# A change to a kernel

A Trainium2 kernel in raw Bass. Each change is traced through the code before it is run; then its result is given, and at the end why.

## The inputs

From the reference program:

~~~python
D_MODEL = 1024
BATCH = 1
SEQ = 256
DEPTH = 2
DEC_BATCH = 8
DEC_SEQ = 8
PAST_LEN = 2048
PAGE_SIZE = 128
MIX_WIDTH = D_MODEL
A_WIDTH = MIX_WIDTH // 2
B_WIDTH = MIX_WIDTH - A_WIDTH
CHUNK_A = 128
A_HEADS = 4
A_HEAD_DIM = A_WIDTH // A_HEADS
B_EXPAND = 128
B_HEADS = B_WIDTH // B_EXPAND
B_DK = B_EXPAND
B_DV = B_WIDTH // B_HEADS
B_QK = B_HEADS * B_DK
CHUNK_B = 64
IN_COLS = 2 * A_WIDTH + 2 * B_QK + 2 * B_WIDTH
SPLITS = [A_WIDTH, 2 * A_WIDTH, 2 * A_WIDTH + B_QK, 2 * A_WIDTH + 2 * B_QK, 2 * A_WIDTH + 2 * B_QK + B_WIDTH]
D_FF = 2816
N_EXPERTS = 8
TOP_K = 2
N_DENSE = (DEPTH + 1) // 2
N_MOE = DEPTH // 2
ALPHA = (2.0 * DEPTH) ** 0.25
BETA = (8.0 * DEPTH) ** -0.25
LN_EPS = 1e-5
RMS_EPS = 1e-6
kernel_name = "hymba_gmlp_hgrn2_deepnorm_adaln_moe_step"
_drawn_inputs = setup_inputs
def setup_inputs(seed: int = 0) -> dict:
    key = jax.random.key(seed)
    ks = jax.random.split(key, 32)
    def nrm(k, shape, scale):
        return jax.random.normal(k, shape, jnp.float32) * scale
    d = D_MODEL
    gate_offset = jnp.concatenate([jnp.zeros((2 * d,), jnp.float32), jnp.ones((d,), jnp.float32),
                                   jnp.zeros((2 * d,), jnp.float32), jnp.ones((d,), jnp.float32)])
    return {
        'x_prompt': nrm(ks[0], (BATCH, SEQ, d), 1.0),
        'x_sample': nrm(ks[1], (DEC_BATCH, DEC_SEQ, d), 1.0),
        'state_hgrn': nrm(ks[2], (DEPTH, DEC_BATCH, B_HEADS, B_DK, B_DV), 0.5),
        'c_prompt': nrm(ks[3], (BATCH, d), 1.0),
        'c_sample': nrm(ks[4], (DEC_BATCH, d), 1.0),
        'w_ada': nrm(ks[5], (DEPTH, d, 6 * d), 0.2 * d ** -0.5),
        'b_ada': nrm(ks[6], (DEPTH, 6 * d), 0.02) + gate_offset,
        'w_in': nrm(ks[7], (DEPTH, d, IN_COLS), d ** -0.5),
        'w_out': nrm(ks[8], (DEPTH, MIX_WIDTH, d), BETA * MIX_WIDTH ** -0.5),
        'a_ln_w': 1.0 + nrm(ks[9], (DEPTH, A_WIDTH), 0.02),
        'a_ln_b': nrm(ks[10], (DEPTH, A_WIDTH), 0.02),
        'a_ws': nrm(ks[11], (DEPTH, A_HEADS, CHUNK_A, CHUNK_A), CHUNK_A ** -0.5),
        'a_bs': 1.0 + nrm(ks[12], (DEPTH, A_HEADS, CHUNK_A), 0.02),
        'lb_logits': nrm(ks[13], (DEPTH, B_QK), 0.5),
        'b_norm_w': 1.0 + nrm(ks[14], (DEPTH, B_DV), 0.02),
        'ln1_w': 1.0 + nrm(ks[15], (DEPTH, d), 0.02),
        'ln1_b': nrm(ks[16], (DEPTH, d), 0.02),
        'ln2_w': 1.0 + nrm(ks[17], (DEPTH, d), 0.02),
        'ln2_b': nrm(ks[18], (DEPTH, d), 0.02),
        'w_ff_gate': nrm(ks[19], (N_DENSE, d, D_FF), d ** -0.5),
        'w_ff_up': nrm(ks[20], (N_DENSE, d, D_FF), d ** -0.5),
        'w_ff_down': nrm(ks[21], (N_DENSE, D_FF, d), BETA * D_FF ** -0.5),
        'w_router': nrm(ks[22], (N_MOE, d, N_EXPERTS), d ** -0.5),
        'e_gate': nrm(ks[23], (N_MOE, N_EXPERTS, d, D_FF), d ** -0.5),
        'e_up': nrm(ks[24], (N_MOE, N_EXPERTS, d, D_FF), d ** -0.5),
        'e_down': nrm(ks[25], (N_MOE, N_EXPERTS, D_FF, d), BETA * D_FF ** -0.5),
    }
def setup_inputs(seed=0):
    import zlib
    import numpy as np
    out = dict(_drawn_inputs(seed))
    spreads = {}
    factors = {'a_ln_w': 8.018, 'a_ln_b': 8.204, 'a_bs': 4.836, 'b_norm_w': 6.038}
    for name, (base, spread) in spreads.items():
        noise = np.random.default_rng([zlib.crc32(name.encode()), seed]).standard_normal(out[name].shape)
        drawn = base * np.exp(spread * noise) if base else spread * noise
        out[name] = __import__('jax').numpy.asarray(drawn.astype(out[name].dtype))
    for name, factor in factors.items():
        out[name] = (out[name] * factor).astype(out[name].dtype)
    return out
~~~

## The kernel

This version passes the check below. Parts that the changes do not touch are left out, as marked.

~~~python
from contextlib import ExitStack
import concourse.bass as bass
from concourse import mybir
ALU = mybir.AluOpType
ACT = mybir.ActivationFunctionType
AX = mybir.AxisListType
F32 = mybir.dt.float32
F32R = mybir.dt.float32r
I32 = mybir.dt.int32
P = 128
class Signal:
    def __init__(self, sem, per=1, base=0):
        self.sem, self.per, self.base = sem, per, base
    def at(self, turn, i=0):
        return turn * self.per + (self.base + i + 1)
def hybrid_trunk(nc, x_prompt, x_sample, state_hgrn, c_prompt, c_sample, w_ada, b_ada, w_in, w_out,
# ... lines 17 to 19 left out
    D = x_prompt.shape[2]
# ... lines 21 to 23 left out
    T = TP + TS
    DEPTH = w_ada.shape[0]
    KD = D // P
    H = a_ws.shape[1]
    AW = H * P
    NE = w_router.shape[2]
    DFF = w_ff_gate.shape[2]
# ... lines 31 to 35 left out
    NT = len(TILES)
    CW = 256
    SLOT = KD * CW
    NFC = DFF // CW
# ... lines 40 to 42 left out
    WIN_ORDER = [6, 7, 4, 5, 8, 9, 2, 3, 0, 1, 10, 11]
# ... lines 44 to 47 left out
    RAW, SPL = 4, 3
# ... lines 49 to 52 left out
    MOE_ORDER = [("gate", 0), ("up", 0)]
# ... lines 54 to 56 left out
    NMC = len(MOE_ORDER)
# ... lines 58 to 66 left out
    for n, key in enumerate(stream):
# ... lines 68 to 72 left out
    NSPLIT = len(split_index)
    SKIP = -NMC % (RAW * SPL)
    assert (NMC + SKIP) % RAW == 0 and NMC % SPL == 0
    MOE_RAW0 = len(stream)
    with ExitStack() as ctx:
        def sb(name, shape, dt=F32, c=ctx):
            return c.enter_context(nc.sbuf_tensor(name, shape, dt))
        def signal(name, per=1, base=0):
            return Signal(ctx.enter_context(nc.semaphore(name)), per, base)
        raw = sb("raw_ring", [P, RAW, SLOT])
        w_hi = sb("w_hi", [P, SPL, SLOT], F32R)
        w_lo = sb("w_lo", [P, SPL, SLOT], F32R)
# ... lines 85 to 87 left out
        ident = sb("ident", [P, P])
        ones = sb("ones", [P, P])
        before = sb("before", [P, P])
# ... lines 91 to 116 left out
            S = sb("S", [P, H, T], c=c1)
# ... lines 118 to 131 left out
        with ExitStack() as c2:
            hf = sb("hf", [P, KD, T], c=c2)
            accT = sb("accT", [P, KD, T], c=c2)
            tok_hi = sb("tok_hi", [P, NT, D], F32R, c=c2)
            tok_lo = sb("tok_lo", [P, NT, D], F32R, c=c2)
            G = sb("G", [P, NT, NE, P], F32R, c=c2)
            GT = sb("GT", [P, NE, T], F32R, c=c2)
            y_hi = sb("y_hi", [P, D], F32R, c=c2)
            y_lo = sb("y_lo", [P, D], F32R, c=c2)
            sil = sb("sil", [P, 2 * T], c=c2)
            aa = sb("aa", [P, 2 * T], c=c2)
# ... lines 143 to 145 left out
            wslot = sb("wslot", [P, NE], c=c2)
            cnt = sb("cnt", [P, 16], c=c2)
            rounds_i = sb("rounds_i", [P, 1], I32, c=c2)
            yf = hf[:, 0:4, :].rearrange("p k t -> p (k t)")[:, 0:D]
            xg_hi, xg_lo = (a[:].rearrange("p k t -> p (k t)")[:, 0:KD * P].rearrange("p (k t) -> p k t", k=KD)
                            for a in (act_hi, act_lo))
            aT_hi, aT_lo = (a[:].rearrange("p k t -> p (k t)")[:, KD * P:KD * P + 2 * P]
# ... lines 153 to 159 left out
        bank = [ctx.enter_context(nc.psum_tensor(f"bank{i}", [P, 512], F32)) for i in range(8)]
# ... lines 161 to 168 left out
        raw_in = [signal(f"raw_in{i}") for i in range(RAW)]
        hi_ready = signal("hi_ready")
        lo_ready = signal("lo_ready")
# ... lines 172 to 245 left out
        GT_mm = signal("GT_mm", NE)
        GT_read = signal("GT_read", NE)
        wsl_mm = signal("wsl_mm")
        wsl_ready = signal("wsl_ready")
        gx_mm = signal("gx_mm", 2)
        xg_hi_ready = signal("xg_hi_ready", 2)
        xg_lo_ready = signal("xg_lo_ready", 2)
        eg_mm = signal("eg_mm", NFC)
        eg_read = signal("eg_read", NFC)
        eu_mm = signal("eu_mm", NFC)
        ea_ready = signal("ea_ready", NFC)
        eT_mm = signal("eT_mm", NFC)
        ea_hi = signal("ea_hi", NFC)
        ea_lo = signal("ea_lo", NFC)
        ed_mm = signal("ed_mm", NFC)
# ... lines 261 to 264 left out
        sc_read = signal("sc_read", KD, base=1)
# ... lines 266 to 283 left out
        def slot_as(buf, s, kind):
            if kind == "down":
                return buf[:, s, :].rearrange("p (j n) -> p j n", n=D)
            return buf[:, s, :].rearrange("p (k n) -> p k n", n=CW)
        def moe_raw(j):
            step = SKIP + j
            s = (MOE_RAW0 + step) % RAW
            use = sum(1 for i in range(j) if (MOE_RAW0 + SKIP + i) % RAW == s)
            per = sum(1 for i in range(NMC) if (MOE_RAW0 + SKIP + i) % RAW == s)
            return s, use, per
        RAW_USES = [sum(1 for n in range(MOE_RAW0) if n % RAW == s) for s in range(RAW)]
        @block.sync
        def _(sp):
# ... lines 297 to 306 left out
            for n, key in enumerate(stream):
                if n >= RAW:
# ... lines 309 to 311 left out
                    else:
                        sp.wait_ge(lo_ready.sem, split_index[old] + 1)
                sp.dma_start(slot_as(raw, n % RAW, key[0]), chunk_source(*key)).then_inc(raw_in[n % RAW].sem, 16)
            sp.wait_ge(rounds_ready.sem, 1)
            rounds = sp.value_load(rounds_i[0:1, 0:1], min_val=1, max_val=NT)
            with sp.Fori(0, rounds) as rd:
                with sp.Fori(0, NE) as e:
                    it = sp.snap(rd * NE + e)
                    for j, (kind, c) in enumerate(MOE_ORDER):
# ... lines 321 to 325 left out
                        sp.wait_ge(lo_ready.sem, it * NMC + (NSPLIT + old + 1))
# ... lines 327 to 329 left out
                        sp.dma_start(slot_as(raw, s, kind), w).then_inc(raw_in[s].sem, 16)
# ... lines 331 to 402 left out
        def loaded(eng, n):
            eng.wait_ge(raw_in[n % RAW].sem, 16 * (n // RAW + 1))
        def chunk_end(key):
            kind, l, c = key
            if kind == "win":
                w = WIN_ORDER.index(c)
                tiles = sum(NT if WIN_ORDER[v] // 2 in (1, 4) else 2 for v in range(w + 1))
                return proj.sem, proj.at(l, tiles - 1)
            if kind == "wout":
                return wo_mm.sem, wo_mm.at(l, 2 * c + 1)
            if kind == "gate":
                return g_mm.sem, g_mm.at(c, 1)
            if kind == "up":
                return u_mm.sem, u_mm.at(c, 1)
            return d_mm.sem, d_mm.at(c, KD - 1)
        def moe_end(j, it):
            kind, c = MOE_ORDER[j]
            s_ = {"gate": eg_mm, "up": eu_mm, "down": ed_mm}[kind]
            return s_.sem, s_.at(it, c)
# ... lines 422 to 427 stand in the diff
        def _(pe):
            def split_mm(out, xh, xl, wh, wl, start, stop, w_moves=False):
                if w_moves:
                    pe.matmul(out, xh, wh, start=start, stop=False)
                    pe.matmul(out, xh, wl, start=False, stop=False)
                    return pe.matmul(out, xl, wh, start=False, stop=stop)
                pe.matmul(out, wh, xh, start=start, stop=False)
                pe.matmul(out, wh, xl, start=False, stop=False)
                return pe.matmul(out, wl, xh, start=False, stop=stop)
            def ada(l, c):
                n = stream.index(("ada", l, c))
                loaded(pe, n)
# ... lines 440 to 445 left out
                w = slot_as(raw, n % RAW, "ada")
# ... lines 447 to 452 left out
            def split_chunk(key):
                i = split_index[key]
                pe.wait_ge(lo_ready.sem, i + 1)
                return [slot_as(b, i % SPL, key[0]) for b in (w_hi, w_lo)]
            n_proj = [0]
            def win(l, w):
                wh, wl = split_chunk(("win", l, WIN_ORDER[w]))
# ... lines 460 to 462 left out
                for m in range(NT if tok else 2):
# ... lines 464 to 466 left out
                    for kk in range(KD):
# ... lines 468 to 471 left out
                        else:
                            cols = slice(m * P, (m + 1) * P)
# ... lines 474 to 518 left out
            for l in range(DEPTH):
# ... lines 520 to 605 left out
                for c in range(NWO):
                    wh, wl = split_chunk(("wout", l, c))
                    for m in range(2):
# ... lines 609 to 611 left out
                        cols = slice(m * P, (m + 1) * P)
# ... lines 613 to 619 left out
                if l == 0:
                    for kind, c in FFN_ORDER:
                        wh, wl = split_chunk((kind, 0, c))
# ... lines 623 to 636 left out
                        done, read, b0 = (g_mm, g_read, 1) if kind == "gate" else (u_mm, a_ready, 3)
                        for m in range(2):
                            if c:
                                pe.wait_ge(read.sem, read.at(c - 1, m))
# ... lines 641 to 644 left out
                            last.then_inc(done.sem, 1)
                    layer_norm(l, 1)
            pe.wait_ge(h_ready.sem, h_ready.at(DEPTH - 1, 3))
            for t, t0, n in VTILES:
                for kk in range(KD):
                    last = pe.matmul(bank[5][0:n, t * NE:(t + 1) * NE], hf[:, kk, t0:t0 + n], w_rt[:, kk, :],
# ... lines 651 to 653 left out
            for t, t0, n in VTILES:
                for half in range(2):
                    if i >= 4:
                        pe.wait_ge(h2_lo.sem, i - 3)
                    for kk in range(4):
                        last = pe.transpose(bank[1 + i % 4][0:n, kk * P:(kk + 1) * P], hf[:, 4 * half + kk, t0:t0 + n],
                                            ident[:])
# ... lines 661 to 663 left out
            for t, t0, n in VTILES:
                for u in range(t):
                    pe.matmul(bank[6][0:n, t * NE:(t + 1) * NE], ones[:, 0:n], sel[:, u, :], start=(u == 0), stop=False)
                pe.matmul(bank[6][0:n, t * NE:(t + 1) * NE], before[0:n, 0:n], sel[0:n, t, :], start=(t == 0), stop=True)
            for t, t0, n in VTILES:
                last = pe.matmul(bank[6][:, NT * NE:(NT + 1) * NE], ones[0:n, :], sel[0:n, t, :],
# ... lines 670 to 672 left out
            pe.wait_ge(rounds_ready.sem, 1)
            rounds = pe.value_load(rounds_i[0:1, 0:1], min_val=1, max_val=NT)
            with pe.Fori(0, rounds) as rd:
                pe.wait_ge(G_ready.sem, G_ready.at(rd))
                for e in range(NE):
                    if e >= 2:
                        pe.wait_ge(GT_read.sem, GT_read.at(rd, e - 2))
                    for t, t0, n in VTILES:
                        last = pe.transpose(bank[3 + e % 2][:, t0:t0 + n], G[0:n, t, e, :].bitcast(F32), ident[0:n, 0:n])
                    last.then_inc(GT_mm.sem, 1)
                for e in range(NE):
                    for t, t0, n in VTILES:
# ... lines 685 to 748 stand in the diff
            for t, t0, n in VTILES:
                for half in range(2):
                    if i >= 4:
                        pe.wait_ge(out_read.sem, i - 3)
                    for kk in range(4):
                        last = pe.transpose(bank[1 + i % 4][0:n, kk * P:(kk + 1) * P], xT[:, 4 * half + kk, t0:t0 + n],
                                            ident[:])
                    last.then_inc(out_T.sem, 1)
                    i += 1
        @block.scalar
        def _(act):
            links = [0]
# ... lines 761 to 764 left out
            done = [0]
            def make_hi(upto):
                while done[0] <= min(upto, NSPLIT - 1):
                    i = done[0]
                    loaded(act, stream.index(split_keys[i]))
                    if i >= SPL:
                        act.wait_ge(*chunk_end(split_keys[i - SPL]))
                    act.activation(w_hi[:, i % SPL, :], raw[:, place[split_keys[i]], :], ACT.Copy).then_inc(hi_ready.sem, 1)
                    done[0] += 1
            def halves(src, ready, ready_at, sig, sig_l, dst):
                for a in range(2):
                    act.wait_ge(ready.sem, ready_at(a))
                    act.activation(dst[:, 4 * a:4 * a + 4, :], src[:, 4 * a:4 * a + 4, :], ACT.Copy).then_inc(sig.sem, 1)
            def layer_norm(l, i):
                act.wait_ge(mean_mm.sem, mean_mm.at(l, i))
                act.activation(nmean[:], bank[7][:, 0:T], ACT.Copy, scale=-1.0 / D).then_inc(mean_ready.sem, 1)
# ... lines 781 to 789 left out
            act.activation(crow[:], crow[:], ACT.Silu).then_inc(crow_silu.sem, 1)
# ... lines 791 to 793 left out
            for l in range(DEPTH):
                halves(hmix, h_ready, lambda a: h_ready.at(l, a), h_hi, l, act_hi)
                base = split_index[("win", l, WIN_ORDER[0])]
                for w in range(NWIN):
# ... lines 798 to 813 left out
                    if w == 1:
                        act.wait_ge(ws_T.sem, ws_T.at(l, 0))
                        act.activation(wsT[:].rearrange("p h t -> p (h t)"), bank[7][:, :], ACT.Copy).then_inc(ws_read.sem, 1)
# ... lines 817 to 832 left out
                for t, t0, n in VTILES:
                    act.wait_ge(kd_T.sem, kd_T.at(l, t))
                    act.activation(kd[0:n, t, :], bank[3 + t][0:n, :], ACT.Copy).then_inc(kd_ready.sem, 1)
                act.wait_ge(sp_mm.sem, sp_mm.at(l, 0))
                act.activation(stp[:].rearrange("p h v -> p (h v)"), bank[6][:, :], ACT.Copy).then_inc(sp_ready.sem, 1)
                act.wait_ge(mx_read.sem, mx_read.at(l, 2))
                act.activation(act_hi[:, 0:H, :], ug[:, 0:H, :], ACT.Copy).then_inc(mix_hi.sem, 1)
                for h in range(H):
                    act.wait_ge(o_mm.sem, o_mm.at(l, h))
                    act.activation(Z[:, h, :], bank[1 + h % 2][:, 0:T], ACT.Copy)
# ... lines 843 to 847 left out
                act.activation(act_hi[:, H:2 * H, :], ug[:, H:2 * H, :], ACT.Copy).then_inc(mix_hi.sem, 1)
# ... lines 849 to 852 left out
                if l == 0:
                    at = {key: split_index[(key[0], 0, key[1])] for key in FFN_ORDER}
                    for c in range(NFC):
                        make_hi(at[("gate", c)] + 2)
                        for m in range(2):
# ... lines 858 to 860 left out
                            act.activation(sil[:, m * T:(m + 1) * T], bank[1 + m][:, 0:T], ACT.Silu).then_inc(g_read.sem, 1)
                        make_hi(at[("up", c)] + 2)
                        act.wait_ge(a_ready.sem, a_ready.at(c, 1))
                        if c:
                            act.wait_ge(d_mm.sem, d_mm.at(c - 1, KD - 1))
                        act.activation(dT_hi.rearrange("p j t -> p (j t)"), aa[:, :], ACT.Copy).then_inc(a_hi.sem, 1)
                    make_hi(at[("down", NFC - 1)] + 2)
                    layer_norm(l, 1)
            act.wait_ge(rt_sub.sem, 1)
            act.activation(lg[:, 1], lg[:, 1], ACT.Exp).then_inc(rt_exp.sem, 1)
            for i, (t, half) in enumerate((t, half) for t in range(NT) for half in range(2)):
                n = TILES[t][1]
                act.wait_ge(h2_T.sem, i + 1)
# ... lines 874 to 922 stand in the diff
                act.wait_ge(out_T.sem, i + 1)
                act.activation(xtok[0:n, t, 512 * half:512 * half + 512], bank[1 + i % 4][0:n, :], ACT.Copy).then_inc(out_read.sem, 1)
        @block.vector
        def _(dve):
            links = [0]
            def link(ins):
                links[0] += 1
                ins.then_inc(dve_link.sem, 1)
                dve.wait_ge(dve_link.sem, links[0])
            done = [0]
            def make_lo(upto):
                while done[0] <= min(upto, NSPLIT - 1):
                    i = done[0]
                    dve.wait_ge(hi_ready.sem, i + 1)
                    dve.tensor_tensor(w_lo[:, i % SPL, :], raw[:, place[split_keys[i]], :],
                                      w_hi[:, i % SPL, :].bitcast(F32), ALU.subtract).then_inc(lo_ready.sem, 1)
                    done[0] += 1
# ... lines 940 to 943 left out
            def modulate(l, i, out):
                sh, sc = 3 * KD * i, 3 * KD * i + KD
                for a in range(2):
                    ks = slice(4 * a, 4 * a + 4)
                    link(dve.tensor_tensor(samples(out[:, ks, TP:T]), samples(xT[:, ks, TP:T]), per_seq(sc + 4 * a, 4), ALU.mult))
                    dve.tensor_tensor(samples(out[:, ks, TP:T]), samples(out[:, ks, TP:T]), per_seq(sh + 4 * a, 4), ALU.add)
                    for kk in range(4 * a, 4 * a + 4):
                        last = dve.tensor_scalar(out[:, kk, 0:TP], xT[:, kk, 0:TP], modT[:, sc + kk, 0:1],
                                                 modT[:, sh + kk, 0:1], ALU.mult, ALU.add)
                    last.then_inc(h_ready.sem, 1)
                for a in range(2):
                    ks = slice(4 * a, 4 * a + 4)
                    dve.wait_ge(h_hi.sem, h_hi.at(l, 2 * i + a))
                    dve.tensor_tensor(act_lo[:, ks, :], out[:, ks, :], act_hi[:, ks, :].bitcast(F32),
                                      ALU.subtract).then_inc(h_lo.sem, 1)
                link(dve.tensor_scalar(xT[:], xT[:], ALPHA, None, ALU.mult))
            def layer_norm(l, i):
                nm = nmean[:].unsqueeze(1).to_broadcast([P, KD, T])
                dve.wait_ge(mean_ready.sem, mean_ready.at(l, i))
                dve.tensor_tensor(xT[:], xT[:], nm, ALU.add).then_inc(zc_ready.sem, 1)
# ... lines 964 to 972 left out
            def modulation(l, part):
                a, b = (0, 2 * KD) if part == 0 else (2 * KD, NM)
                dve.wait_ge(ada_used.sem, ada_index[("ada", l, (b * P) // CW - 1)] + 1)
# ... lines 976 to 981 left out
            def add_channels(l):
# ... lines 983 to 986 left out
                dve.tensor_tensor(xT[:, :, TP:T], xT[:, :, TP:T], hf[:, :, TP:T], ALU.add).then_inc(z_ready.sem, 1)
# ... lines 988 to 1011 left out
            for l in range(DEPTH):
# ... lines 1013 to 1016 left out
                for w in range(NWIN):
                    make_lo(min(base + w + 2, base + NWIN - 1))
                    if w == 2:
# ... lines 1020 to 1024 left out
                        dve.tensor_scalar(k[:], fe[:], -1.0, 1.0, ALU.mult, ALU.add).then_inc(fg_ready.sem, 1)
# ... lines 1026 to 1032 left out
                    if w == 4:
                        dve.wait_ge(ws_T.sem, ws_T.at(l, 1))
                        dve.tensor_tensor(wsS[:], bank[7][0:TS, 0:H * TS].rearrange("p (h t) -> p h t", h=H),
                                          same_seq[:].unsqueeze(1).to_broadcast([TS, H, TS]), ALU.mult).then_inc(ws_read.sem, 1)
                    def blocks(ap, n, hb):
                        return ap[:, :, 0:n].rearrange("p h (b j) -> p h b j", j=2 * hb)
                    if w >= 4 and w - 4 < NL - 1:
# ... lines 1040 to 1047 left out
                        dve.tensor_tensor(d4[:, :, :, hb:2 * hb], b4[:, :, :, hb:2 * hb], mid, ALU.subtract).then_inc(D_ready.sem, 1)
# ... lines 1049 to 1054 left out
                        dve.tensor_tensor(z4[:, :, :, hb:2 * hb], e4[:, :, :, hb:2 * hb], blocks(q, n, hb)[:, :, :, hb:2 * hb],
                                          ALU.mult).then_inc(Z_ready.sem, 1)
# ... lines 1057 to 1098 left out
                dve.tensor_tensor(k[:], k[:], D_[:], ALU.mult).then_inc(qk_ready.sem, 1)
                for t, t0, n in VTILES:
                    dve.wait_ge(mx_mm.sem, mx_mm.at(l, t))
                    dve.tensor_tensor(ug[:, 0:H, t0:t0 + n], ug[:, 0:H, t0:t0 + n],
                                      bank[6 + t % 2][:, 0:H * n].rearrange("p (h t) -> p h t", h=H), ALU.mult).then_inc(mx_read.sem, 1)
                if l == 0:
                    modulation(0, 1)
                for h in range(H):
# ... lines 1107 to 1109 left out
                    dve.tensor_tensor(iexp, itok[0:TS, 2, hs].unsqueeze(1).to_broadcast([TS, NB, P]),
                                      in_seq[:].unsqueeze(2).to_broadcast([TS, NB, P]), ALU.mult).then_inc(ix_ready.sem, 1)
                    if h == 0:
                        dve.wait_ge(mix_hi.sem, mix_hi.at(l, 0))
                        dve.tensor_tensor(act_lo[:, 0:H, :], ug[:, 0:H, :], act_hi[:, 0:H, :].bitcast(F32),
                                          ALU.subtract).then_inc(mix_lo.sem, 1)
# ... lines 1116 to 1133 left out
                dve.tensor_tensor(act_lo[:, H:2 * H, :], ug[:, H:2 * H, :], act_hi[:, H:2 * H, :].bitcast(F32),
                                  ALU.subtract).then_inc(mix_lo.sem, 1)
# ... lines 1136 to 1142 left out
                for m in range(KD):
# ... lines 1144 to 1148 left out
                    dve.tensor_tensor(tmp.rearrange("p (b s) -> p b s", s=DS), b[:, TP:T].rearrange("p (b s) -> p b s", s=DS),
                                      modT[:, gt + m, 1:NC].unsqueeze(2).to_broadcast([P, NB, DS]), ALU.mult).then_inc(wo_read.sem, 1)
# ... lines 1151 to 1157 left out
                if l == 0:
                    at = {key: split_index[(key[0], 0, key[1])] for key in FFN_ORDER}
                    def gather_down(c):
                        make_lo(at[("down", c)] + 2)
                        for m in range(KD):
# ... lines 1163 to 1165 left out
                            if c == 0:
                                dve.tensor_copy(accT[:, m, :], b).then_inc(d_read.sem, 1)
                            else:
                                dve.wait_ge(d_read.sem, i - KD + 1)
                                dve.tensor_tensor(accT[:, m, :], accT[:, m, :], b, ALU.add).then_inc(d_read.sem, 1)
                    for c in range(NFC):
# ... lines 1172 to 1174 left out
                        for m in range(2):
# ... lines 1176 to 1179 left out
                            dve.tensor_tensor(aa[:, m * T:(m + 1) * T], sil[:, m * T:(m + 1) * T], bank[3 + m][:, 0:T],
                                              ALU.mult).then_inc(a_ready.sem, 1)
                        dve.wait_ge(a_hi.sem, a_hi.at(c))
                        dve.tensor_tensor(dT_lo.rearrange("p j t -> p (j t)"), aa[:, :],
                                          dT_hi.rearrange("p j t -> p (j t)").bitcast(F32), ALU.subtract).then_inc(a_lo.sem, 1)
                    gather_down(NFC - 1)
                    dve.wait_ge(d_read.sem, KD * NFC)
# ... lines 1187 to 1196 left out
            dve.tensor_tensor(lg[:, 1], lg[:, 0], over_e(0), ALU.subtract).then_inc(rt_sub.sem, 1)
            for i, (t, half) in enumerate((t, half) for t in range(NT) for half in range(2)):
                n = TILES[t][1]
                cols = slice(512 * half, 512 * half + 512)
                dve.wait_ge(h2_hi.sem, i + 1)
                dve.tensor_tensor(tok_lo[0:n, t, cols], bank[1 + i % 4][0:n, :], tok_hi[0:n, t, cols].bitcast(F32),
                                  ALU.subtract).then_inc(h2_lo.sem, 1)
# ... lines 1204 to 1206 left out
            link(dve.tensor_tensor(lg[:, 1], lg[:, 1], over_e(2), ALU.mult))
            for t in range(NT):
                mine = lg[:, 1, t, :].unsqueeze(2).to_broadcast([P, NE, NE])
                other = lg[:, 1, t, :].unsqueeze(1).to_broadcast([P, NE, NE])
                dve.tensor_tensor(cmp[:, 0, t], other, mine, ALU.is_gt)
                link(dve.tensor_tensor(cmp[:, 1, t], other, mine, ALU.is_equal))
                link(dve.tensor_tensor(cmp[:, 1, t], cmp[:, 1, t], lower_e[:], ALU.mult))
                link(dve.tensor_tensor(cmp[:, 0, t], cmp[:, 0, t], cmp[:, 1, t], ALU.add))
                link(dve.tensor_reduce(lg[:, 2, t, :], cmp[:, 0, t], AX.X, ALU.add))
            dve.tensor_scalar(sel, lg[:, 2], TOP_K - 0.5, None, ALU.is_lt).then_inc(sel_ready.sem, 1)
            dve.wait_ge(sel_ready.sem, 1)
            link(dve.tensor_tensor(lg[:, 4], lg[:, 1], sel, ALU.mult))
            link(dve.tensor_reduce(red[:, 3, :], lg[:, 4], AX.X, ALU.add))
            link(dve.reciprocal(red[:, 4, :], red[:, 3, :]))
            link(dve.tensor_tensor(comb, lg[:, 4], over_e(4), ALU.mult))
            dve.wait_ge(pos_mm.sem, 1)
            link(dve.tensor_copy(cnt[:, 0:NE], bank[6][:, NT * NE:(NT + 1) * NE]))
            link(dve.tensor_reduce(cnt[:, 8:9], cnt[:, 0:NE], AX.X, ALU.max))
            link(dve.tensor_scalar(cnt[:, 9:10], cnt[:, 8:9], P + 0.5, 1.0, ALU.is_gt, ALU.add))
            link(dve.tensor_scalar(cnt[:, 10:11], cnt[:, 8:9], 2 * P + 0.5, None, ALU.is_gt))
            link(dve.tensor_tensor(cnt[:, 11:12], cnt[:, 9:10], cnt[:, 10:11], ALU.add))
            dve.tensor_copy(rounds_i[:], cnt[:, 11:12]).then_inc(rounds_ready.sem, 1)
            for t, t0, n in VTILES:
                last = dve.scalar_tensor_tensor(posm[0:n, t, :], bank[6][0:n, t * NE:(t + 1) * NE], 1.0, sel[0:n, t, :],
                                                ALU.add, ALU.mult)
            link(last)
            for t, t0, n in VTILES:
                last = dve.tensor_scalar(posm[0:n, t, :], posm[0:n, t, :], -1.0, None, ALU.add)
            link(last)
            dve.memset(accT[:], 0.0).then_inc(sc_read.sem, 1)
            dve.wait_ge(rounds_ready.sem, 1)
            rounds = dve.value_load(rounds_i[0:1, 0:1], min_val=1, max_val=NT)
            with dve.Fori(0, rounds) as rd:
                dve.wait_ge(sc_read.sem, rd * (NE * KD) + 1)
                for e in range(NE):
                    for t, t0, n in VTILES:
                        last = dve.tensor_scalar(G[0:n, t, e, :], col_iota[0:n, :], posm[0:n, t, e:e + 1], None, ALU.is_equal)
                last.then_inc(G_ready.sem, 1)
                dve.wait_ge(G_ready.sem, G_ready.at(rd))
                for t, t0, n in VTILES:
# ... lines 1247 to 1299 stand in the diff
_INS = ['x_prompt', 'x_sample', 'state_hgrn', 'c_prompt', 'c_sample', 'w_ada', 'b_ada', 'w_in', 'w_out', 'a_ln_w', 'a_ln_b',
        'a_ws', 'a_bs', 'lb_logits', 'b_norm_w', 'ln1_w', 'ln1_b', 'ln2_w', 'ln2_b', 'w_ff_gate', 'w_ff_up', 'w_ff_down',
        'w_router', 'e_gate', 'e_up', 'e_down']
_OUTS = [((1, 256, 1024), 'float32'), ((8, 8, 1024), 'float32'), ((2, 1, 4, 128, 128), 'float32'),
         ((2, 8, 4, 128, 128), 'float32'), ((2, 1, 128, 512), 'float32'), ((2, 8, 8, 512), 'float32')]
def kernel(**inputs):
    import numpy as _np
    import concourse.bacc as _bacc
    from concourse import mybir as _mybir
    from concourse.bass_utils import run_bass_kernel_spmd as _run
    nc = _bacc.Bacc("TRN2", target_bir_lowering=False, num_devices=1)
    arrays, args = {}, []
    for name in _INS:
        a = _np.ascontiguousarray(inputs[name])
        arrays[f"in_{name}_dram"] = a
        args.append(nc.dram_tensor(f"in_{name}_dram", a.shape, _mybir.dt.from_np(a.dtype), kind="ExternalInput").ap())
    for i, (shape, dtype) in enumerate(_OUTS):
        dt = _mybir.dt.from_np(_np.dtype(dtype))
        args.append(nc.dram_tensor(f"out_{i}_dram", shape, dt, kind="ExternalOutput").ap())
# ... lines 1319 to 1321 left out
~~~

## The check

Each version is built for the chip and then run in the instruction-level simulator with its race detector on. The run must end, and the outputs must be finite and agree with the reference within bounds. A version can fail by a data race, a semaphore race, a deadlock, NaN or inf, wrong values, a read of memory that it has not written, or a refusal by the build. The simulator fills memory that was never written with NaN and refuses most reads of bytes that still belong to an earlier tile. The race detector takes semaphore waits and drains, with what follows from them, as order. Queue order serves between TensorE's matmuls and transposes, except in the row-tile case below; on another engine it does not order a compute instruction's write after an earlier compute instruction's read, whatever the distance. It also counts as data races, when nothing orders them, two engines on one PSUM bank and 32-partition quadrant, reads included; two matmuls from different row tiles of one tiling mode into one bank and quadrant; and two Pool instructions in which different Q7 cores both read or both write the same 16 partitions, the cores being counted from each operand's start partition. A wait on an engine's compute instruction covers its earlier compute instructions. Most reads of SBUF or PSUM bytes last written under another tensor's name are refused, padding included.

## Change 1, to the kernel above

~~~diff
--- before.py
+++ after.py
@@ -422,6 +422,7 @@
         split_keys = [key for key in stream if key[0] != "ada"]
         sel, comb, posm = lg[:, 3], lg[:, 5], lg[:, 6]
         TOP_K = 2
+        GX_BANKS, SC_BANKS = (0, 4), (7, 2, 0, 4)
         NROWS, NFIRST = 7 * DEPTH + 5, 2 * NT + 1
         VTILES = [(0, 0, P), (1, P, P), (2, TP, TS)]
         @block.tensor
@@ -685,64 +686,83 @@
                         last = pe.matmul(bank[5][:, e:e + 1], G[0:n, t, e, :].bitcast(F32), comb[0:n, t, e:e + 1],
                                          start=(t == 0), stop=(t == NT - 1))
                 last.then_inc(wsl_mm.sem, 1)
-                with pe.Fori(0, NE) as e:
-                    it = pe.snap(rd * NE + e)
-                    def weights(j):
-                        pe.wait_ge(lo_ready.sem, it * NMC + (NSPLIT + j + 1))
-                        return [slot_as(b, (NSPLIT + j) % SPL, MOE_ORDER[j][0]) for b in (w_hi, w_lo)]
-                    pe.wait_ge(sc_read.sem, it * KD + 1)
+                def turn(it, c):
+                    pe.wait_ge(ea_ready.sem, ea_ready.at(it, c))
+                    if c:
+                        pe.wait_ge(ea_lo.sem, ea_lo.at(it, c - 1))
+                    for j in range(2):
+                        last = pe.transpose(bank[7][:, j * P:(j + 1) * P],
+                                            aa[:, c % 2 * CW + j * P:c % 2 * CW + (j + 1) * P], ident[:])
+                    last.then_inc(eT_mm.sem, 1)
+                def gather(e):
+                    slots = slice(e, e + 1) if isinstance(e, int) else bass.ds(e, 1)
                     for half in range(2):
                         for kk in range(4):
                             f0 = (4 * half + kk) * P
-                            out = bank[(7, 0)[half]][:, kk * P:(kk + 1) * P]
+                            out = bank[GX_BANKS[half]][:, kk * P:(kk + 1) * P]
                             for i, part in enumerate((tok_hi, tok_lo)):
                                 for t, t0, n in VTILES:
                                     last = pe.matmul(out, part[0:n, t, f0:f0 + P],
-                                                     G[0:n, t, bass.ds(e, 1), :].rearrange("p o s -> p (o s)"),
+                                                     G[0:n, t, slots, :].rearrange("p o s -> p (o s)"),
                                                      start=(i == 0 and t == 0), stop=(i == 1 and t == NT - 1))
                         last.then_inc(gx_mm.sem, 1)
-                    def turn(c):
-                        pe.wait_ge(ea_ready.sem, ea_ready.at(it, c))
-                        if c:
-                            pe.wait_ge(ea_lo.sem, ea_lo.at(it, c - 1))
-                        for j in range(2):
-                            last = pe.transpose(bank[7][:, j * P:(j + 1) * P],
-                                                aa[:, c % 2 * CW + j * P:c % 2 * CW + (j + 1) * P], ident[:])
-                        last.then_inc(eT_mm.sem, 1)
-                    for j, (kind, c) in enumerate(MOE_ORDER):
-                        if kind == "down":
-                            if c == NFC - 1:
-                                turn(c)
-                            wh, wl = weights(j)
-                            pe.wait_ge(ea_lo.sem, ea_lo.at(it, c))
-                            for i in range(2):
-                                for half in range(2):
-                                    cols = slice(512 * half, 512 * half + 512)
-                                    last = split_mm(bank[5 + half][:, :], aT_hi[:, i, :], aT_lo[:, i, :],
-                                                    wh[:, i, cols], wl[:, i, cols], c == 0 and i == 0,
-                                                    c == NFC - 1 and i == 1, w_moves=True)
-                            last.then_inc(ed_mm.sem, 1)
-                            continue
+                def chunk(it, j):
+                    kind, c = MOE_ORDER[j]
+                    pe.wait_ge(lo_ready.sem, it * NMC + (NSPLIT + j + 1))
+                    wh, wl = [slot_as(b, (NSPLIT + j) % SPL, kind) for b in (w_hi, w_lo)]
+                    if kind == "down":
+                        pe.wait_ge(ea_lo.sem, ea_lo.at(it, c))
+                        for i in range(2):
+                            for half in range(2):
+                                cols = slice(512 * half, 512 * half + 512)
+                                last = split_mm(bank[5 + half][:, :], aT_hi[:, i, :], aT_lo[:, i, :],
+                                                wh[:, i, cols], wl[:, i, cols], c == 0 and i == 0,
+                                                c == NFC - 1 and i == 1, w_moves=True)
+                        last.then_inc(ed_mm.sem, 1)
+                        return
+                    done, read, b0 = (eg_mm, eg_read, 1) if kind == "gate" else (eu_mm, ea_ready, 3)
+                    if j == 0:
+                        pe.wait_ge(xg_lo_ready.sem, xg_lo_ready.at(it, 1))
+                    if (kind, c) == ("gate", 1):
+                        pe.wait_ge(sc_read.sem, it * KD + 1)
+                    if c >= 2:
+                        pe.wait_ge(read.sem, read.at(it, c - 2))
+                    for kk in range(KD):
+                        last = split_mm(bank[b0 + c % 2][:, 0:CW], xg_hi[:, kk, :], xg_lo[:, kk, :],
+                                        wh[:, kk, :], wl[:, kk, :], kk == 0, kk == KD - 1, w_moves=True)
+                    last.then_inc(done.sem, 1)
+                def rest_of(it, following):
+                    for j in range(1, NMC):
+                        kind, c = MOE_ORDER[j]
                         if kind == "up" and c:
-                            turn(c - 1)
-                        wh, wl = weights(j)
-                        done, read, b0 = (eg_mm, eg_read, 1) if kind == "gate" else (eu_mm, ea_ready, 3)
-                        if j == 0:
-                            pe.wait_ge(xg_lo_ready.sem, xg_lo_ready.at(it, 1))
-                        if c >= 2:
-                            pe.wait_ge(read.sem, read.at(it, c - 2))
-                        for kk in range(KD):
-                            last = split_mm(bank[b0 + c % 2][:, 0:CW], xg_hi[:, kk, :], xg_lo[:, kk, :],
-                                            wh[:, kk, :], wl[:, kk, :], kk == 0, kk == KD - 1, w_moves=True)
-                        last.then_inc(done.sem, 1)
+                            turn(it, c - 1)
+                        if j == NMC - 1:
+                            turn(it, c)
+                            if following is not None:
+                                gather(following)
+                        chunk(it, j)
+                def scatter(it, e):
+                    slots = slice(e, e + 1) if isinstance(e, int) else bass.ds(e, 1)
+                    to_tok = GT[:, slots, :].rearrange("p o t -> p (o t)")
                     for m in range(KD):
                         pe.wait_ge(yw_lo.sem, yw_lo.at(it, m // 4))
-                        if m >= 2:
-                            pe.wait_ge(sc_read.sem, sc_read.at(it, m - 2))
-                        out = bank[(7, 0)[m % 2]][:, 0:T]
-                        to_tok = GT[:, bass.ds(e, 1), :].rearrange("p o t -> p (o t)")
+                        if m >= 4:
+                            pe.wait_ge(sc_read.sem, sc_read.at(it, m - 4))
+                        out = bank[SC_BANKS[m % 4]][:, 0:T]
                         pe.matmul(out, y_hi[:, m * P:(m + 1) * P], to_tok, start=True, stop=False)
                         pe.matmul(out, y_lo[:, m * P:(m + 1) * P], to_tok, start=False, stop=True).then_inc(sc_mm.sem, 1)
+                first = pe.snap(rd * NE)
+                gather(0)
+                chunk(first, 0)
+                with pe.Fori(0, NE - 1) as e:
+                    it = pe.snap(rd * NE + e)
+                    following = pe.snap(rd * NE + e + 1)
+                    rest_of(it, pe.snap(e + 1))
+                    chunk(following, 0)
+                    scatter(it, e)
+                it = pe.snap(rd * NE + (NE - 1))
+                rest_of(it, None)
+                scatter(it, NE - 1)
             layer_norm(DEPTH - 1, 1)
             pe.wait_ge(x_ready.sem, x_ready.at(DEPTH - 1, 1))
             i = 0
@@ -874,49 +894,66 @@
                 act.activation(tok_hi[0:n, t, 512 * half:512 * half + 512], bank[1 + i % 4][0:n, :], ACT.Copy).then_inc(h2_hi.sem, 1)
             act.wait_ge(rounds_ready.sem, 1)
             rounds = act.value_load(rounds_i[0:1, 0:1], min_val=1, max_val=NT)
+            at_e = {key: j for j, key in enumerate(MOE_ORDER)}
             with act.Fori(0, rounds) as rd:
                 for e in range(NE):
                     act.wait_ge(GT_mm.sem, GT_mm.at(rd, e))
                     act.activation(GT[:, e, :], bank[3 + e % 2][:, 0:T], ACT.Copy).then_inc(GT_read.sem, 1)
-                with act.Fori(0, NE) as e:
-                    it = act.snap(rd * NE + e)
-                    act.wait_ge(sc_read.sem, it * KD + 1)
-                    done_e = [0]
-                    def expert_hi(upto):
-                        while done_e[0] <= min(upto, NMC - 1):
-                            j = done_e[0]
-                            s, use, per = moe_raw(j)
-                            act.wait_ge(raw_in[s].sem, it * (16 * per) + 16 * (RAW_USES[s] + use + 1))
-                            if j >= SPL:
-                                act.wait_ge(*moe_end(j - SPL, it))
-                            act.activation(w_hi[:, (NSPLIT + j) % SPL, :], raw[:, s, :], ACT.Copy).then_inc(hi_ready.sem, 1)
-                            done_e[0] += 1
-                    at = {key: j for j, key in enumerate(MOE_ORDER)}
-                    expert_hi(1)
+                def expert_hi(it, first, upto, wrap=False):
+                    for j in range(first, upto + 1):
+                        s, use, per = moe_raw(j)
+                        act.wait_ge(raw_in[s].sem, it * (16 * per) + 16 * (RAW_USES[s] + use + 1))
+                        if j >= SPL:
+                            act.wait_ge(*moe_end(j - SPL, it))
+                        elif wrap is not None:
+                            act.wait_ge(*moe_end(NMC + j - SPL, wrap))
+                        act.activation(w_hi[:, (NSPLIT + j) % SPL, :], raw[:, s, :], ACT.Copy).then_inc(hi_ready.sem, 1)
+                def tokens(it):
                     for half in range(2):
                         act.wait_ge(gx_mm.sem, gx_mm.at(it, half))
                         act.activation(xg_hi[:, 4 * half:4 * half + 4, :].rearrange("p k s -> p (k s)"),
-                                       bank[(7, 0)[half]][:, :], ACT.Copy).then_inc(xg_hi_ready.sem, 1)
-                    def silu(c):
-                        expert_hi(at[("gate", c)] + 2)
-                        act.wait_ge(eg_mm.sem, eg_mm.at(it, c))
-                        if c >= 2:
-                            act.wait_ge(ea_ready.sem, ea_ready.at(it, c - 2))
-                        act.activation(sil[:, c % 2 * CW:(c % 2 + 1) * CW], bank[1 + c % 2][:, 0:CW], ACT.Silu).then_inc(eg_read.sem, 1)
-                    silu(0)
-                    for c in range(NFC):
-                        if c + 1 < NFC:
-                            silu(c + 1)
+                                       bank[GX_BANKS[half]][:, :], ACT.Copy).then_inc(xg_hi_ready.sem, 1)
+                def silu(it, c):
+                    act.wait_ge(eg_mm.sem, eg_mm.at(it, c))
+                    if c >= 2:
+                        act.wait_ge(ea_ready.sem, ea_ready.at(it, c - 2))
+                    act.activation(sil[:, c % 2 * CW:(c % 2 + 1) * CW], bank[1 + c % 2][:, 0:CW], ACT.Silu).then_inc(eg_read.sem, 1)
+                def turned(it, c):
+                    act.wait_ge(eT_mm.sem, eT_mm.at(it, c))
+                    if c:
+                        act.wait_ge(ed_mm.sem, ed_mm.at(it, c - 1))
+                    act.activation(aT_hi.rearrange("p j s -> p (j s)"), bank[7][:, 0:CW], ACT.Copy).then_inc(ea_hi.sem, 1)
+                def expert(it, following):
+                    silu(it, 0)
+                    done_e = SPL
+                    for c in range(NFC - 1):
+                        upto = min(at_e[("gate", c + 1)] + 2, NMC - 1)
+                        expert_hi(it, done_e, upto)
+                        done_e = upto + 1
+                        silu(it, c + 1)
                         if c == NFC - 2:
-                            expert_hi(NMC - 1)
-                        act.wait_ge(eT_mm.sem, eT_mm.at(it, c))
-                        if c:
-                            act.wait_ge(ed_mm.sem, ed_mm.at(it, c - 1))
-                        act.activation(aT_hi.rearrange("p j s -> p (j s)"), bank[7][:, 0:CW], ACT.Copy).then_inc(ea_hi.sem, 1)
+                            expert_hi(it, done_e, NMC - 1)
+                        turned(it, c)
+                    if following is not None:
+                        expert_hi(following, 0, 0, wrap=it)
+                    turned(it, NFC - 1)
+                    if following is not None:
+                        expert_hi(following, 1, 1, wrap=it)
+                        tokens(following)
                     for half in range(2):
                         act.wait_ge(y_read.sem, y_read.at(it, half))
                         act.activation(y_hi[:, 512 * half:512 * half + 512], yf[:, 512 * half:512 * half + 512],
                                        ACT.Copy).then_inc(yw_hi.sem, 1)
+                    if following is not None:
+                        expert_hi(following, 2, 2, wrap=it)
+                first = act.snap(rd * NE)
+                act.wait_ge(sc_read.sem, first * KD)
+                expert_hi(first, 0, SPL - 1, wrap=None)
+                tokens(first)
+                with act.Fori(0, NE - 1) as e:
+                    it = act.snap(rd * NE + e)
+                    expert(it, act.snap(rd * NE + e + 1))
+                expert(act.snap(rd * NE + (NE - 1)), None)
             layer_norm(DEPTH - 1, 1)
             for i, (t, half) in enumerate((t, half) for t in range(NT) for half in range(2)):
                 n = TILES[t][1]
@@ -1247,53 +1284,70 @@
                     last = dve.tensor_scalar(posm[0:n, t, :], posm[0:n, t, :], -float(P), None, ALU.add)
                 dve.wait_ge(wsl_mm.sem, wsl_mm.at(rd))
                 dve.tensor_copy(wslot[:], bank[5][:, 0:NE]).then_inc(wsl_ready.sem, 1)
-                with dve.Fori(0, NE) as e:
-                    it = dve.snap(rd * NE + e)
-                    done_e = [0]
-                    def expert_lo(upto):
-                        while done_e[0] <= min(upto, NMC - 1):
-                            j = done_e[0]
-                            s = moe_raw(j)[0]
-                            dve.wait_ge(hi_ready.sem, it * NMC + (NSPLIT + j + 1))
-                            dve.tensor_tensor(w_lo[:, (NSPLIT + j) % SPL, :], raw[:, s, :],
-                                              w_hi[:, (NSPLIT + j) % SPL, :].bitcast(F32), ALU.subtract).then_inc(lo_ready.sem, 1)
-                            done_e[0] += 1
-                    at_e = {key: j for j, key in enumerate(MOE_ORDER)}
-                    dve.wait_ge(sc_read.sem, it * KD + 1)
-                    expert_lo(1)
+                def expert_lo(it, first, upto):
+                    for j in range(first, upto + 1):
+                        s = moe_raw(j)[0]
+                        dve.wait_ge(hi_ready.sem, it * NMC + (NSPLIT + j + 1))
+                        dve.tensor_tensor(w_lo[:, (NSPLIT + j) % SPL, :], raw[:, s, :],
+                                          w_hi[:, (NSPLIT + j) % SPL, :].bitcast(F32), ALU.subtract).then_inc(lo_ready.sem, 1)
+                def tokens(it):
                     for half in range(2):
                         dve.wait_ge(xg_hi_ready.sem, xg_hi_ready.at(it, half))
                         ks = slice(4 * half, 4 * half + 4)
-                        dve.tensor_tensor(xg_lo[:, ks, :].rearrange("p k s -> p (k s)"), bank[(7, 0)[half]][:, :],
+                        dve.tensor_tensor(xg_lo[:, ks, :].rearrange("p k s -> p (k s)"), bank[GX_BANKS[half]][:, :],
                                           xg_hi[:, ks, :].rearrange("p k s -> p (k s)").bitcast(F32),
                                           ALU.subtract).then_inc(xg_lo_ready.sem, 1)
-                    def gated(c):
-                        expert_lo(at_e[("up", c)] + 2)
-                        dve.wait_ge(eu_mm.sem, eu_mm.at(it, c))
-                        dve.wait_ge(eg_read.sem, eg_read.at(it, c))
-                        if c >= 2:
-                            dve.wait_ge(eT_mm.sem, eT_mm.at(it, c - 2))
-                        cs = slice(c % 2 * CW, (c % 2 + 1) * CW)
-                        dve.tensor_tensor(aa[:, cs], sil[:, cs], bank[3 + c % 2][:, 0:CW], ALU.mult).then_inc(ea_ready.sem, 1)
-                    gated(0)
-                    for c in range(NFC):
-                        dve.wait_ge(ea_hi.sem, ea_hi.at(it, c))
-                        dve.tensor_tensor(aT_lo.rearrange("p j s -> p (j s)"), bank[7][:, 0:CW],
-                                          aT_hi.rearrange("p j s -> p (j s)").bitcast(F32), ALU.subtract).then_inc(ea_lo.sem, 1)
-                        if c + 1 < NFC:
-                            gated(c + 1)
-                    dve.wait_ge(wsl_ready.sem, wsl_ready.at(rd))
+                def gated(it, c):
+                    dve.wait_ge(eu_mm.sem, eu_mm.at(it, c))
+                    dve.wait_ge(eg_read.sem, eg_read.at(it, c))
+                    if c >= 2:
+                        dve.wait_ge(eT_mm.sem, eT_mm.at(it, c - 2))
+                    cs = slice(c % 2 * CW, (c % 2 + 1) * CW)
+                    dve.tensor_tensor(aa[:, cs], sil[:, cs], bank[3 + c % 2][:, 0:CW], ALU.mult).then_inc(ea_ready.sem, 1)
+                def turned(it, c):
+                    dve.wait_ge(ea_hi.sem, ea_hi.at(it, c))
+                    dve.tensor_tensor(aT_lo.rearrange("p j s -> p (j s)"), bank[7][:, 0:CW],
+                                      aT_hi.rearrange("p j s -> p (j s)").bitcast(F32), ALU.subtract).then_inc(ea_lo.sem, 1)
+                def expert(it, following):
+                    gated(it, 0)
+                    for c in range(NFC - 1):
+                        expert_lo(it, 3 * c + 3, 3 * c + 4)
+                        turned(it, c)
+                        expert_lo(it, 3 * c + 5, min(3 * c + 5, NMC - 1))
+                        gated(it, c + 1)
+                    if following is not None:
+                        expert_lo(following, 0, 0)
+                    turned(it, NFC - 1)
+                    if following is not None:
+                        expert_lo(following, 1, 1)
+                        tokens(following)
                     dve.wait_ge(ed_mm.sem, ed_mm.at(it, NFC - 1))
+                def add_up(it, e, following):
+                    col = slice(e, e + 1) if isinstance(e, int) else bass.ds(e, 1)
                     for half in range(2):
-                        dve.tensor_scalar(yf[:, 512 * half:512 * half + 512], bank[5 + half][:, :], wslot[:, bass.ds(e, 1)],
+                        dve.tensor_scalar(yf[:, 512 * half:512 * half + 512], bank[5 + half][:, :], wslot[:, col],
                                           None, ALU.mult).then_inc(y_read.sem, 1)
                     for half in range(2):
                         cols = slice(512 * half, 512 * half + 512)
                         dve.wait_ge(yw_hi.sem, yw_hi.at(it, half))
                         dve.tensor_tensor(y_lo[:, cols], yf[:, cols], y_hi[:, cols].bitcast(F32), ALU.subtract).then_inc(yw_lo.sem, 1)
+                    if following is not None:
+                        expert_lo(following, 2, 2)
                     for m in range(KD):
                         dve.wait_ge(sc_mm.sem, sc_mm.at(it, m))
-                        dve.tensor_tensor(accT[:, m, :], accT[:, m, :], bank[(7, 0)[m % 2]][:, 0:T], ALU.add).then_inc(sc_read.sem, 1)
+                        dve.tensor_tensor(accT[:, m, :], accT[:, m, :], bank[SC_BANKS[m % 4]][:, 0:T], ALU.add).then_inc(sc_read.sem, 1)
+                first = dve.snap(rd * NE)
+                expert_lo(first, 0, SPL - 1)
+                dve.wait_ge(wsl_ready.sem, wsl_ready.at(rd))
+                tokens(first)
+                with dve.Fori(0, NE - 1) as e:
+                    it = dve.snap(rd * NE + e)
+                    following = dve.snap(rd * NE + e + 1)
+                    expert(it, following)
+                    add_up(it, e, following)
+                it = dve.snap(rd * NE + (NE - 1))
+                expert(it, None)
+                add_up(it, NE - 1, None)
             dve.wait_ge(sc_read.sem, rounds * (NE * KD) + 1)
             add_channels(DEPTH - 1)
             layer_norm(DEPTH - 1, 1)
~~~

### Trace

1. Hunks in order.
 - Hunk 1 adds `GX_BANKS = (0, 4)` and `SC_BANKS = (7, 2, 0, 4)`.
 - Hunk 2 (TensorE) peels the expert loop. `gather` goes into banks 0 and 4 (was 7 and 0), and the next expert's gather and gate 0 are pulled ahead. The scatter rotates over four banks, and the `sc_read` wait moves from before the gather to gate 1.
 - Hunk 3 (ScalarE) gives `expert_hi` a `wrap` argument, prefetches chunks 0 to 2 of the following expert, and makes `tokens` read banks 0 and 4.
 - Hunk 4 (VectorE) is the matching reorder of `expert_lo`, `gated`, `turned`, `tokens` and `add_up`.
 - No tensor or semaphore is added.

2. Constants. D=1024, so KD=8 and NFC=2816/256=11. The middle of `MOE_ORDER` is left out, but `expert_lo(it, 3 * c + 3, 3 * c + 4)` and the gate/up/down indexing fit gate 0=0, up 0=1, gate c=3c-1, up c=3c, down c-1=3c+1, last down=32. NMC is then 33, a multiple of SPL=3 as the assert requires, so slot `(NSPLIT + j) % SPL` repeats per expert.

3. Chunk counts, ScalarE. Chunks 0, 1, 2 come from the prologue or the previous expert. At c=0, upto = 2+2 = 4, giving 3, 4. At c=1, upto = 7, giving 5, 6, 7. At c=9, upto = 29+2 = 31, giving 29 to 31, then 32. VectorE gives 3, 4, 5 at c=0; 6, 7, 8 at c=1; 30, 31, 32 at c=9. Both emit 33 per expert in the same order, so the `it * NMC` counts hold.

4. Does the reorder deadlock at the start of an expert? PE: up 0 (j=1), gate 1 (2), turn 0, up 1 (3), down 0 (4). ACT: silu 0, hi 3 (waits gate 0), hi 4 (waits up 0), silu 1 (waits gate 1), turned 0 (waits `eT_mm` 0). DVE: gated 0, lo 3, lo 4, turned 0, lo 5. Up 1 needs lo 3, which needs hi 3, which needs only gate 0. Turn 0 needs gated 0, which needs up 0 and silu 0. Nothing closes on itself.

5. Middle trip c=1. ACT hi 5 waits gate 1, hi 6 up 1, hi 7 down 0; down 0 needs `ea_lo` 0, from DVE turned 0, which follows ACT turned 0 of the previous trip. Silu 2 waits gate 2, whose lo 5 comes after hi 5. Progress continues.

6. End trip. PE: gate 10, turn 9, up 10, down 9, turn 10, `gather(following)`, down 10, then `chunk(following, 0)`. ACT: hi(following, 0) waits chunk 33+0-3=30, up 10. Its raw slot equals chunk 32's; lo 32 is issued on VectorE before gated 10, so the load can come. The sync queue's wait index lies in lines 321 to 325, left out. hi(following, 1) waits 31, down 9, issued before the gather. hi(following, 2) waits 32, after the y evacuation. VectorE's `y_read` depends only on down 10. No cycle appears.

7. Gather into bank 4 while an expert runs: could a reader of up 9 (bank 3+9%2=4) still be there? Before the gather PE passed `turn(it, 10)`, with `pe.wait_ge(ea_ready.sem, ea_ready.at(it, c))`; ea_ready 10 covers the earlier gated 9. Bank 0 held the previous scatter's m=2 and 6, and gate 1 waited `it * KD + 1`, which counts all of those reads plus the memset. Both close inside the loop.

8. The same gather in the prologue: `gather(0)` follows `last.then_inc(wsl_mm.sem, 1)` directly and contains no wait. Who last used banks 0 and 4 there? `pe.transpose(bank[3 + e % 2][:, t0:t0 + n], ...)` uses bank 3 for even e and bank 4 for odd e, so e=7 writes bank 4. ACT reads it by `act.activation(GT[:, e, :], bank[3 + e % 2][:, 0:T], ACT.Copy).then_inc(GT_read.sem, 1)`.
 PE waits: e=2 waits `GT_read.at(rd, 0)`, e=7 waits `GT_read.at(rd, 5)`. At rd=0 those values are 1 to 6. Values 7 and 8 are never awaited by PE in this run of lines. The line numbers run from 673 to 685 without a gap, so no wait hides there.

9. Could another wait supply the order? After e=7's transposes PE issues 8×3 wslot matmuls into bank 5; none waits on ACT. `G_ready` is passed earlier and comes from VectorE before the transposes. `first = pe.snap(rd * NE)` is no semaphore. `gather(0)` half 0 writes bank 0 and half 1 writes `bank[GX_BANKS[1]]` = bank 4, columns 0 to 511. ACT's read of bank 4, columns 0 to T-1 = 319, starts after `GT_mm` reaches 8 and has no edge to the gather. The first PE wait on ACT-derived work is `xg_lo_ready`, or `lo_ready`, in `chunk(first, 0)`, after the write. In the removed code the first gather wrote banks 7 and 0, leaving bank 4 until up 1, which is behind `xg_lo_ready`; ACT's tokens come after all its GT copies there.

10. The Trainium skill's page on PSUM says that two engines on one bank and quadrant at once collide and that the hardware does not arbitrate. Here it is also a plain overwrite: the gather may replace GT's e=7 data before the copy. Twenty-four wslot matmuls and half 0 lie between, but that distance is not an order. A data race in every round, beginning with rd=0.

11. Remaining places. Bank 0 at the prologue in rd=1: G_ready follows VectorE's `sc_read` wait, so the last scatter reads are behind it. Scatter bank 7: `chunk(it, 32)` waited `ea_lo` 10, after both readers. Bank 2: gate 9's silu is behind ea_ready 9. Banks 0 and 4: `chunk(following, 0)` waited `xg_lo_ready`. m≥4 waits `sc_read.at(it, m - 4)`. These are closed.

12. Operand overwrites. `xg_hi` for the following expert is written after `gx_mm`, issued after up 10, and TensorE matmuls complete in order. Columns 0 to 255 of `sil` are rewritten after the next gate 0, itself behind ea_ready 10. `wrap=None` in the prologue skips the chunk wait, but ACT has passed `GT_mm` of this round, which PE signals after all its older matmuls. `act.wait_ge(sc_read.sem, first * KD)` is one lower than before; the GT_mm path already carries the full count.

13. Legality. VectorE's add takes one PSUM input, `bank[SC_BANKS[m % 4]]`; its other input is `accT`. The matmul outputs fit one bank: 320 or 512 fp32 columns. `slice(e, e + 1)` and `bass.ds(e, 1)` give the same shape. Nothing suggests a refusal.

14. Weighing. The peeled schedule appears free of deadlock and its in-loop bank reuse is guarded. The prologue `gather(0)` writes bank 4 with no path from ScalarE's GT copy of e=7, on every schedule and in the first round, before any expert chunk runs. The forecast is a reported data race on PSUM bank 4 between the gather matmul and that activation.

Verdict before the run: it fails with a data race (chance of passing: 4 in 100).

### Result

The version failed with a data race.

~~~text
PsumBankConflict: PSUM bank conflict (core 0): PE WRITE(bank4) and the earlier Activation READ(bank4) both use PSUM bank 4, partitions 0-31, and nothing orders them: the earlier instruction is Activation instruction #256 and engine PE is only synchronized with Activation instructions through #254.
Prior Instruction I-8483 : ACT Activation wait:S[GT_mm]>=R[Activation_tmp_8480] out=[dt.float32r@GT_set+2240:[[2560, 128], [1, 320]]] in=[dt.float32@bank4_set:[[512, 128], [1, 320]], 0, 1, 0] func=ActivationFunctionType.Copy  update:S[GT_read]++1
Current Instruction I-5867 :  PE Matmult out=[dt.float32@bank4_set:[[512, 128], [1, 128]]] in=[dt.float32r@G_set:[[3072, 128], [1, 128]], dt.float32r@tok_hi_set+512:[[3072, 128], [1, 128]]] start_tensor_calc=True stop_tensor_calc=False tile_size=(128, 128) tile_position=(0, 0) 
~~~

## Trying a fix

Steps 8 and 9 found this fault. Activation #256 reads bank 4 and writes GT at +2240 = 7 × 320, so it is the e=7 copy; PE has seen ScalarE only through #254, e=5, when I-5867 of `gather(0)` writes bank 4. PE must wait for `GT_read` of e=7 before that gather.

~~~diff
--- before.py
+++ after.py
@@ -753,4 +753,5 @@
                         pe.matmul(out, y_lo[:, m * P:(m + 1) * P], to_tok, start=False, stop=True).then_inc(sc_mm.sem, 1)
                 first = pe.snap(rd * NE)
+                pe.wait_ge(GT_read.sem, GT_read.at(rd, NE - 1))
                 gather(0)
                 chunk(first, 0)
~~~

The wait reaches (rd + 1) × 8, which covers the e=7 copy before either gather half. ScalarE makes its eight copies waiting only on `GT_mm`, already issued by PE, so no cycle forms. Later `GT_read` increments need the next round's transposes, behind this wait. Loop trips already have `ea_ready` for bank 4. What remains is a fault hidden later, in the left-out sync lines or the lowered `sc_read` wait; the traced orders make that unlikely. Chance of passing: 90 in 100.

The patched version passed the check.

The run confirms that the added wait clears the reported fault, and shows no second one; the patched version was not run on a chip. The patch cures the fault and keeps the new schedule. It gives up the overlap of half 0 in bank 0 with the last `GT` copies; a wait before half 1 would keep that, but was not tried. The lowered `sc_read` wait passed as part of the whole and was not tested alone.

## Why change 1 failed

The deciding rule, in the stated check and on the Trainium skill's PSUM page, is that two engines may not use one bank and quadrant unordered. Before the change the first gather used banks 7 and 0. Bank 4 was next written by up 1, behind `xg_lo_ready`, which follows ScalarE's token copies, queued after its `GT` copies. A chip could raise a collision or overwrite expert 7's data; whether the timing ever overlaps is not run.

The trace in hindsight. The forecast was right, by the true cause. Steps 8 and 9 decided it.

False details. Step 6: "depends only on down 10". VectorE's queue also puts `tokens(following)`, waiting on `xg_hi_ready`, before `y_read` in every expert but the last; no cycle follows. Step 13: "320 or 512 fp32 columns". Gather matmuls write 128, and gate and up write 256; all still fit a bank. Step 4: "hi 3, which needs only gate 0". It also waits on `raw_in` for its chunk's load; no cycle follows. Step 11: "`chunk(following, 0)` waited `xg_lo_ready`". A round's last expert has no such chunk. There its own gate 0 waited `xg_lo_ready` and its gate 1 `sc_read` at `it * KD + 1` for bank 0, and `turn(it, 10)` waited `ea_ready` 10 for bank 4, so both stay closed.

Step 2's order rests on the left-out middle of `MOE_ORDER`, and step 6 left the sync wait open. The patched version's pass settles the deadlock and in-loop reuse doubts in the simulator for those inputs.

To carry over. When an access is moved to another PSUM bank, list the last uses of that bank by other engines, reads and writes, in the code before it. Count whether the moved access's waits, direct or through another engine, reach the final trips of those uses, since a two-bank rotation that waits on e - 2 leaves the last two reads unawaited.
